# A change to a kernel

A Trainium2 kernel in raw Bass. Each change is traced through the code before it is run; then its result is given, and at the end why.

## The inputs

From the reference program:

~~~python
D_MODEL = 1024
BATCH = 1
SEQ = 256
DEPTH = 2
HEAD_DIM = 64
HEADS_PER_MIXER = 4
N_MIXERS = 4
N_HEADS = N_MIXERS * HEADS_PER_MIXER
MIX_WIDTH = N_HEADS * HEAD_DIM
QKV_WIDTH = 3 * HEADS_PER_MIXER * HEAD_DIM
Q_BLOCK = 128
IDX_HEADS = 8
IDX_DIM = 64
DSA_TOPK = 256
DILATED_PAIRS = ((128, 1), (512, 4), (2048, 16))
MOBA_BLOCK = 256
MOBA_TOPK = 3
N_ALIBI_MIXERS = 3
N_ALIBI_HEADS = N_ALIBI_MIXERS * HEADS_PER_MIXER
ALIBI_MAX_EXP = 8.0
N_IN = N_MIXERS * QKV_WIDTH + IDX_HEADS * IDX_DIM + IDX_DIM + IDX_HEADS
D_FF = 2816
N_EXPERTS = 8
TOP_K_EXPERTS = 2
D_FF_EXPERT = 3584
EXPERT_BLOCK = 128
NORM_EPS = 1e-6
ADA_INIT_SCALE = 0.5
kernel_name = "hybrid_sb_dsa_dilated_moba_moe_block"
_drawn_inputs = setup_inputs
def setup_inputs(seed: int = 0) -> dict:
    key = jax.random.key(seed)
    ks = jax.random.split(key, 17)
    n_dense = (DEPTH + 1) // 2
    n_moe = DEPTH // 2
    f32 = jnp.float32
    def nrm(k, shape, fan_in):
        return jax.random.normal(k, shape, f32) * fan_in ** -0.5
    def gain(k, shape):
        return 1.0 + 0.02 * jax.random.normal(k, shape, f32)
    return {
        'x': jax.random.normal(ks[0], (BATCH, SEQ, D_MODEL), f32),
        'c': jax.random.normal(ks[1], (BATCH, D_MODEL), f32),
        'w_ada': nrm(ks[2], (DEPTH, D_MODEL, 6 * D_MODEL), D_MODEL) * ADA_INIT_SCALE,
        'b_ada': 0.02 * jax.random.normal(ks[3], (DEPTH, 6 * D_MODEL), f32),
        'g_mix': gain(ks[4], (DEPTH, D_MODEL)),
        'w_in': nrm(ks[5], (DEPTH, D_MODEL, N_IN), D_MODEL),
        'g_heads': gain(ks[6], (DEPTH, N_HEADS, HEAD_DIM)),
        'w_out': nrm(ks[7], (DEPTH, MIX_WIDTH, D_MODEL), MIX_WIDTH),
        'g_ffn': gain(ks[8], (DEPTH, D_MODEL)),
        'w_ff_gate': nrm(ks[9], (n_dense, D_MODEL, D_FF), D_MODEL),
        'w_ff_up': nrm(ks[10], (n_dense, D_MODEL, D_FF), D_MODEL),
        'w_ff_down': nrm(ks[11], (n_dense, D_FF, D_MODEL), D_FF),
        'w_router': nrm(ks[12], (n_moe, D_MODEL, N_EXPERTS), D_MODEL),
        'w_exp_gate': nrm(ks[13], (n_moe, N_EXPERTS, D_MODEL, D_FF_EXPERT), D_MODEL),
        'w_exp_up': nrm(ks[14], (n_moe, N_EXPERTS, D_MODEL, D_FF_EXPERT), D_MODEL),
        'w_exp_down': nrm(ks[15], (n_moe, N_EXPERTS, D_FF_EXPERT, D_MODEL), D_FF_EXPERT),
        'g_final': gain(ks[16], (D_MODEL,)),
    }
def setup_inputs(seed=0):
    import zlib
    import numpy as np
    out = dict(_drawn_inputs(seed))
    spreads = {}
    factors = {'g_heads': 3.708, 'g_ffn': 3.318, 'g_final': 2.875}
    for name, (base, spread) in spreads.items():
        noise = np.random.default_rng([zlib.crc32(name.encode()), seed]).standard_normal(out[name].shape)
        drawn = base * np.exp(spread * noise) if base else spread * noise
        out[name] = jnp.asarray(drawn.astype(out[name].dtype))
    for name, factor in factors.items():
        out[name] = (out[name] * factor).astype(out[name].dtype)
    return out
~~~

## The kernel

This version passes the check below. Parts that the changes do not touch are left out, as marked.

~~~python
from contextlib import ExitStack
import numpy as np
import concourse.bass as bass
from concourse import mybir
F32 = mybir.dt.float32
I32 = mybir.dt.int32
U32 = mybir.dt.uint32
ALU = mybir.AluOpType
ACT = mybir.ActivationFunctionType
AX_X = mybir.AxisListType.X
P = 128
T = 256
D = 1024
KC = D // P
DEPTH = 2
HD = 64
NH = 4
MIX = 4
QKV = 3 * NH * HD
IH = 8
# ... lines 21 to 25 left out
CW = 512
# ... lines 27 to 37 left out
SQ = P + T
ALIBI = 12
C_IDENT, C_ONES = 0, P
C_FOLD = 2 * P
# ... lines 42 to 49 left out
STICK, SPARSE, DILATED, LOCAL = range(MIX)
SEQ = (STICK, DILATED, LOCAL, SPARSE)
SLOPE_NO = {SPARSE: 0, DILATED: 1, LOCAL: 2}
TOPK_STEPS = DSA_K // 8
def plan(l):
    late = iter(range(4, 10) if l == 0 else range(9, ADA))
    out = []
    def add(*steps):
        out.extend(steps)
# ... lines 59 to 68 left out
    def ada():
        add(*[("ada", i) for what, i in out if what == "sum" and ("ada", i) not in out])
    def head(n, lo, hi):
        if lo <= n < hi:
            add(("score", n))
        if lo <= n - 2 < hi:
            add(("turn", n - 2))
        if lo <= n - 3 < hi:
            add(("pv", n - 3))
            if (n - 3) % NH == NH - 1:
                add(("out", 1 + (n - 3) // NH))
    if l == 0:
        proj(0)
        ada_sum()
        proj(1, 2, 3)
    else:
        ada_sum()
# ... lines 86 to 91 stand in the diff
            proj(6 + t)
    ada_sum()
    proj(9, 10)
    ada()
# ... lines 96 to 129 left out
    ada()
    head(8, 0, B1)
    proj(22)
    head(9, 0, B1)
    ada_sum()
# ... lines 135 to 142 stand in the diff
    if g < 5:
        return ("idxq" if g < 4 else "idxkw", l, 0)
    s, t = divmod(g - 5, 5)
    return ("qk" if t < 4 else "v", l, SEQ[s])
def stream():
    out = [("ada", 0, i) for i in range(4)]
    for l in range(DEPTH):
        for what, n in PLANS[l]:
            key = {"proj": lambda: group_key(l, n), "sum": lambda: ("ada", l, n)}.get(what, lambda: None)()
# ... lines 152 to 154 left out
        if l == 0:
            rest = [("ada", 0, 10), ("ada", 0, 11)] + [("ada", 1, i) for i in range(9)]
# ... lines 157 to 162 left out
PLANS = [plan(l) for l in range(DEPTH)]
STREAM = stream()
BASE = len(STREAM)
SHIFT = -BASE % SLOTS
# ... lines 167 to 172 stand in the diff
    out = []
    while i < len(STREAM) and STREAM[i][0] == "ada":
        out.append(STREAM[i])
        i += 1
    return out
ADA_ORDER = [k for k in STREAM if k[0] == "ada"]
ADA_NO = {k: n for n, k in enumerate(ADA_ORDER)}
CAPS = (64, 96, 160)
UNITS = {1: [("half", 0)], 2: [("half", 0), ("quarter", 64)], 3: [("wide", 0), ("quarter", 128)],
# ... lines 182 to 210 left out
def build(nc, x, c, w_ada, b_ada, g_mix, w_in, g_heads, w_out, g_ffn, w_ff_gate, w_ff_up, w_ff_down,
          w_router, w_exp_gate, w_exp_up, w_exp_down, g_final, ctab_in, btab_in, out):
    with ExitStack() as ctx:
        def sb(name, shape, dt=F32):
            return ctx.enter_context(nc.sbuf_tensor(name, shape, dt))
        def sem(name):
            return ctx.enter_context(nc.semaphore(name))
# ... lines 218 to 220 left out
        xs = sb("xs", [P, 2, D])
        xn = sb("xn", [P, 2, D])
        hT = sb("hT", [P, KC, T])
# ... lines 224 to 232 left out
        st = sb("st", [P, 64])
# ... lines 234 to 241 left out
        qkT = part(2 * 4 * T).rearrange("p (b t n) -> p b t n", b=2, t=4)
# ... lines 243 to 246 left out
        sc = part(2 * SQ).rearrange("p (b n) -> p b n", b=2)
        selm = part(SQ)
        zb = part(NH * SQ).rearrange("p (h n) -> p h n", h=NH)
        eb = part(NH * SQ).rearrange("p (h n) -> p h n", h=NH)
        relu = zb[:, 0:2]
# ... lines 252 to 257 stand in the diff
        mn = part(24).rearrange("p (b h) -> p b h", b=2)
        den = part(24).rearrange("p (b h) -> p b h", b=2)
        rden = part(24).rearrange("p (b h) -> p b h", b=2)
        At.at = 0
# ... lines 262 to 264 left out
        ys = part(2 * D).rearrange("p (q n) -> p q n", q=2)
        yacc = part(2 * D).rearrange("p (b n) -> p b n", b=2)
# ... lines 267 to 300 left out
        def expert_of(eng, r, last=NE - 1):
# ... lines 302 to 306 left out
        gfin = bt[:, 0:3, :].rearrange("p a n -> p (a n)")[:, 0:D]
        bank = [ctx.enter_context(nc.psum_tensor(f"bank{i}", [P, CW], F32)) for i in range(8)]
        full = [sem(f"full{i}") for i in range(SLOTS)]
        s_const, s_const2 = sem("const_in"), sem("late_const_in")
        s_tab, s_x, s_rows = sem("tables_in"), sem("x_in"), sem("rows_in")
        s_wr, s_gfin, s_out = sem("router_in"), sem("gfinal_in"), sem("out_done")
        setup_t, setup_c = sem("setup_transposed"), sem("setup_copied")
# ... lines 314 to 319 stand in the diff
        is_p, is_a, is_v = sem("index_scores"), sem("index_relu"), sem("index_sum")
        z_p, z_v, sp_r = sem("stick_scores"), sem("stick_scores_copied"), sem("stick_softplus")
        ze_a = sem("stick_exp_ln")
        suf_p, stT_v, stA_a = sem("stick_suffix"), sem("stick_log_weights"), sem("stick_weights")
        s_p, n_v, e_a = sem("scores"), sem("biased_scores"), sem("exponentials")
        pt_p, pt_c = sem("weights_transposed"), sem("weights_copied")
        o_p, o_v = sem("mixer_output"), sem("mixer_output_copied")
        hr_v, hq_a, on_v = sem("head_square_sums"), sem("head_roots"), sem("heads_normed")
        wo_p, x_v = sem("mixed"), sem("x_updated")
        gu_p, sg_a, h_v, y_p = sem("gate_up"), sem("silu"), sem("hidden"), sem("ffn_out")
        lgt_p, lgt_v, wr_v = sem("router_parts"), sem("router_parts_copied"), sem("router_weights_spread")
        r_p, r_v, r_a, route_v = sem("router_product"), sem("router_step"), sem("router_exp"), sem("routed")
        sel_v, gat_p, xall_a, xsT_v = sem("one_hots"), sem("gathered"), sem("gathered_a"), sem("expert_tokens")
        full_g = [sem(f"gate_in{i}") for i in range(KP)]
        full_u = [sem(f"up_in{i}") for i in range(KP)]
        full_d = [sem(f"down_in{i}") for i in range(3)]
        g_used, u_used, d_used = sem("gate_pieces_used"), sem("up_pieces_used"), sem("down_pieces_used")
        eg_p, eu_p, esg_a, eh_v = sem("expert_gate"), sem("expert_up"), sem("expert_silu"), sem("expert_hidden")
        et_p, et_a, ey_p = sem("expert_hidden_t"), sem("expert_hidden_t_copied"), sem("expert_out")
        selg_v, sgt_p, sgt_a = sem("scatter_weights"), sem("scatter_transposed"), sem("scatter_matrix")
        ys_a, ys_v, sct_p = sem("expert_out_copied_a"), sem("expert_out_copied_v"), sem("scattered")
        yzero_v, yacc_v = sem("banks_cleared"), sem("y_summed")
        dv, fin_a, fin_v = sem("vector_chain"), sem("final_act"), sem("final_ready")
        ident = ct[:, C_IDENT:C_IDENT + P]
        ones = ct[:, C_ONES:C_ONES + P]
        fold = ct[:, C_FOLD:C_FOLD + 32]
# ... lines 346 to 353 left out
        def released(key):
            kind, l, i = key
            turn = SEQ.index(i) if kind in ("qk", "v") else 0
            return {"ada": (ada_p, ADA_NO.get(key, 0) + 1), "idxq": (proj_p, 25 * l + 4), "idxkw": (proj_p, 25 * l + 5),
# ... lines 358 to 360 left out
        def released_by(lo, hi):
            return [released(key) for key in STREAM[-SLOTS:] if PLACE[key][0] * KC * CW < hi
                    and (PLACE[key][0] + 1) * KC * CW > lo]
        def done(n, i):
            return i + 1 if i < ITEMS[n] - 1 else 4
        def share(n, i):
# ... lines 367 to 372 stand in the diff
            return (min(FF, (j + 1) * CW) - j * CW) // P
        block = ctx.enter_context(nc.Block())
        @block.sync
        def _(sp):
            def source(key):
                kind, l, i = key
                kview = lambda w, a, b: w[:, a:b].rearrange("(c p) n -> p c n", p=P)
                if kind == "ada":
                    return kview(w_ada[l], i * CW, (i + 1) * CW), slot(key, CW)
                if kind == "idxq":
                    return kview(w_in[l], MIX * QKV, MIX * QKV + CW), slot(key, CW)
# ... lines 384 to 397 left out
            def gate_bias(l, kind):
                a = (3 * kind + 2) * D
                sp.dma_start(gates[:, kind, :], b_ada[l:l + 1, a:a + D].to_broadcast([P, D])).then_inc(s_gbias, 16)
            later = [0, 1]
            def load(key):
                s, u = PLACE[key]
                n = STREAM.index(key)
                if n >= SLOTS:
                    old = STREAM[n - SLOTS]
                    sp.wait_ge(*released(old))
                    if later == [0, 1] and old[0] == "ffg" or later == [1] and old[:2] == ("idxq", 1):
                        kind = later.pop(0)
                        sp.wait_ge(x_v, 4 * kind + 4)
                        gate_bias(1, kind)
                src, dst = source(key)
                sp.dma_start(dst, src).then_inc(full[s], 16)
# ... lines 414 to 419 left out
            for n, key in enumerate(STREAM):
                load(key)
                if n == 1:
                    sp.dma_start(xs[:, :, :], x[0].rearrange("(b p) n -> p b n", p=P)).then_inc(s_x, 16)
# ... lines 424 to 438 left out
            for J in range(NE * ES):
# ... lines 440 to 462 left out
                sp.dma_start(ed[:, 6, :], rows_of(w_exp_down, j0 + 3 * P, P, 0, D)).then_inc(full_d[2], 16)
            sp.wait_ge(n_v, DEPTH * ALIBI)
            sp.dma_start(gfin, g_final.rearrange("(a n) -> a n", a=1).to_broadcast([P, D])).then_inc(s_gfin, 16)
            for b in range(2):
                sp.wait_ge(fin_v, b + 1)
                sp.dma_start(out[0, b * P:(b + 1) * P, :], xn[:, b, :]).then_inc(s_out, 16)
            sp.wait_ge(s_out, 32)
        @block.tensor
        def _(pe):
# ... lines 472 to 482 left out
            def ada_early(i):
# ... lines 484 to 486 left out
                for t in range(4):
                    last = mm(bank[2][:, t:t + 1], early[i % 2][:, t * P:(t + 1) * P], fold[:, 0:1], start=True, stop=True)
                last.then_inc(ada_p, 1)
            def ada(key):
# ... lines 491 to 495 left out
                else:
                    for q in range(4):
                        last = mm(bank[2][32 * q:32 * q + 32, 0:4], fold,
# ... lines 499 to 515 stand in the diff
            def group(G):
                if G >= 2:
                    pe.wait_ge(proj_c, G - 1)
                return bank[G % 2]
            pe.wait_ge(s_const, 16)
            pe.wait_ge(s_rows, 80)
            nc.tensor.transpose(bank[4][:, 0:P], rows[:, :], ident)
            nc.tensor.transpose(bank[4][:, P:P + 24], rows2[:, :], ident[0:24, 0:24]).then_inc(setup_t, 1)
# ... lines 524 to 532 left out
            for l in range(DEPTH):
# ... lines 534 to 536 left out
                def project(g):
                    key = group_key(l, g)
                    arrived(pe, key)
                    o = group(25 * l + g)
                    if key[0] == "idxkw":
                        w = slot(key, HD + IH)
# ... lines 543 to 552 stand in the diff
                            for k in range(KC):
                                last = mm(o[:, b * T:(b + 1) * T], hT[:, k, b * P:(b + 1) * P], w[:, k, :],
                                          start=(k == 0), stop=(k == KC - 1))
                    else:
                        w = slot(key, CW)
                        t = g if key[0] == "idxq" else (g - 5) % 5
                        for k in range(KC):
                            last = mm(o[:, 0:T], w[:, k, t * P:(t + 1) * P], hT[:, k, :], start=(k == 0), stop=(k == KC - 1))
                    last.then_inc(proj_p, 1)
                def half(h):
# ... lines 563 to 568 stand in the diff
                    if h >= 4:
                        pe.wait_ge(is_a, IH * l + h - 3)
                    o = bank[4 + h % 4]
                    mm(o[:, 0:P], iq[half(h), h // 2, 0:P], ik[half(h), 0:P], start=True, stop=True)
                    mm(o[:, P:SQ], iq[half(h), h // 2, P:T], ik[half(h), :], start=True, stop=True).then_inc(is_p, 1)
                def stick_scores(h):
                    pe.wait_ge(is_a, IH * l + 5 + h)
                    pe.wait_ge(proj_c, 25 * l + 9)
                    q, k = qkT[half(h), 0, h // 2, :], qkT[half(h), 0, 2 + h // 2, :]
                    mm(bank[4 + h][:, 0:T], k[:, 0:P], q, start=True, stop=True)
                    mm(bank[4 + h][:, T:SQ], k[:, P:T], q[:, P:T], start=True, stop=True).then_inc(z_p, 1)
                def stick_sums(h):
                    if h == 0 and l == 0:
                        pe.wait_ge(s_const2, 16)
                    pe.wait_ge(sp_r, NH * l + h + 1)
# ... lines 584 to 587 left out
                    mm(o[:, T:SQ], ct[:, C_NEGTRI:C_NEGTRI + P], eb[:, h, T:SQ], start=True, stop=True).then_inc(suf_p, 1)
                def pv(m, h, wt, o):
                    v = values(m)
                    mm(o[:, h * HD:(h + 1) * HD], wt[:, 0:P], v[:, 0, h * HD:(h + 1) * HD], start=True, stop=True)
                    dst = o[:, T + h * HD:T + (h + 1) * HD]
                    mm(dst, wt[:, P:T], v[:, 0, h * HD:(h + 1) * HD], start=True, stop=False)
                    return mm(dst, wt[:, T:SQ], v[:, 1, h * HD:(h + 1) * HD], start=False, stop=True)
                def out_bank(m):
                    if 4 * l + m:
                        pe.wait_ge(o_v, 4 * l + m)
                def stick_out():
                    pe.wait_ge(proj_c, 25 * l + 10)
                    for h in range(NH):
                        pe.wait_ge(stA_a, NH * l + h + 1)
                        if h == 0:
# ... lines 603 to 620 stand in the diff
                    if n >= 2:
                        pe.wait_ge(pt_c, N - 1)
                    for t in range(3):
                        last = nc.tensor.transpose(bank[6 + n % 2][:, t * P:(t + 1) * P],
                                                   ex[:, n % 2, t * P:(t + 1) * P], ident)
                    last.then_inc(pt_p, 1)
                def apply(n):
                    m, h = 1 + n // NH, n % NH
                    pe.wait_ge(pt_c, ALIBI * l + n + 1)
                    if h == 0:
                        pe.wait_ge(proj_c, 25 * l + 10 + 5 * m)
                        out_bank(m)
                    pv(m, h, pt[:, n % 2, :], bank[3]).then_inc(o_p, 1)
                for what, n in PLANS[l]:
                    if what == "proj":
# ... lines 636 to 641 stand in the diff
                        stick_scores(n)
                    elif what == "suf":
                        stick_sums(n)
# ... lines 645 to 651 stand in the diff
                        apply(n)
                turn(norm_no(l, 1))
                turned(norm_no(l, 1))
                for b in range(2):
                    for hf in range(2):
                        if b == 0:
                            arrived(pe, ("wout", l, hf))
                        w = slot(("wout", l, hf), CW)
                        for k in range(KC):
                            last = mm(bank[4 + 2 * hf + b][:, :], hT[:, k, b * P:(b + 1) * P], w[:, k, :],
# ... lines 662 to 702 left out
            for k in range(KC):
                g = k % 4
                last = mm(bank[0][32 * g:32 * g + 32, 0:T], wr4[:, k, :], hT[:, k, :],
# ... lines 706 to 708 left out
            for b in range(2):
                last = mm(bank[1][:, b * NE:(b + 1) * NE], lgT[:, b * P:(b + 1) * P], fold[:, 0:NE], start=True, stop=True)
            last.then_inc(r_p, 1)
            pe.wait_ge(sel_v, 1)
            mm(bank[1][:, 0:NE], ct[:, C_TRIU:C_TRIU + P], chosen[:, 0, :], start=True, stop=True)
            mm(bank[1][:, NE:2 * NE], ones, chosen[:, 0, :], start=True, stop=False)
# ... lines 715 to 722 stand in the diff
                                  sel[:, b, h * T:(h + 1) * T], start=(b == 0), stop=(b == 1))
                    if k % 2:
                        last.then_inc(gat_p, 1)
            def hidden(r, J, n, i, a, unit, c=0):
# ... lines 727 to 858 left out
            def scatter(r, n):
                tiles = range(2 if n > 2 else 1)
                for hf in range(2):
                    pe.wait_ge((ys_a, ys_v)[hf], r + 1)
# ... lines 863 to 874 left out
            with nc.Fori(0, NE, engines=PE, head_slot={PE[0]: 0}) as r:
                pe.wait_ge(xsT_v, r + 1)
                which = class_of(pe, r)
# ... lines 878 to 888 left out
        def _(ve):
            ts, tt, stt = nc.vector.tensor_scalar, nc.vector.tensor_tensor, nc.vector.scalar_tensor_tensor
            ttr = nc.vector.tensor_tensor_reduce
            count = {}
            def signal(ins, s):
                ins.then_inc(s, 1)
                count[s.name] = count.get(s.name, 0) + 1
            def own(s):
                ve.wait_ge(s, count[s.name])
            def then(ins):
                signal(ins, dv)
                own(dv)
# ... lines 901 to 944 left out
            def ada_take_all(keys):
                while taken[0] <= ADA_NO[keys[-1]]:
                    ada_take(ADA_ORDER[taken[0]])
                    taken[0] += 1
            def ada(keys, wait=True):
                for key in keys:
                    if ADA_NO[key]:
                        ada_take_all([ADA_ORDER[ADA_NO[key] - 1]])
                    ada_sum(key)
                if wait and keys:
                    ada_take_all(keys)
# ... lines 956 to 970 stand in the diff
                        w = which // 2
                        ins = ts(hT[:, k, :], src, acol[:, l, w, k:k + 1],
                                 mcol[:, l, 24 * w + k:24 * w + k + 1], ALU.mult, ALU.add)
                    signal(ins, tr_v)
            def add_to_x(kind, hf, b, n):
                tmp = zb.rearrange("p h n -> p (h n)")[:, (n % 2) * CW:(n % 2 + 1) * CW]
                own(ada_c)
                if count.get(x_v.name, 0) > 1:
                    ve.wait_ge(x_v, count[x_v.name] - 1)
                then(tt(tmp, bank[4 + 2 * hf + b][:, :], gates[:, kind, hf * CW:(hf + 1) * CW], ALU.mult))
                part = xs[:, b, hf * CW:(hf + 1) * CW]
                signal(tt(part, part, tmp, ALU.add), x_v)
# ... lines 983 to 996 left out
            def biased(l, n):
                N = ALIBI * l + n
                ve.wait_ge(s_p, N + 1)
                if N == 0:
                    ve.wait_ge(s_tab, 16)
                if n >= 2:
                    ve.wait_ge(e_a, N - 1)
# ... lines 1004 to 1010 left out
            def weights_out(l, n):
                ve.wait_ge(pt_p, ALIBI * l + n + 1)
# ... lines 1013 to 1015 left out
            def head_sums(m, o):
                own(o_v)
                then(tt(sq, o, o, ALU.mult))
                signal(nc.vector.tensor_reduce(st[:, 8:40].rearrange("p (b a) -> p b a", b=2)[:, :, m * NH:(m + 1) * NH],
                                               sq.rearrange("p b (a d) -> p b a d", d=HD), AX_X, ALU.add), hr_v)
            def mixer_out(l, s):
                m = SEQ[s]
                dst = xn[:, :, m * T:(m + 1) * T]
                ve.wait_ge(o_p, 13 * l + 1 + NH * s)
# ... lines 1025 to 1027 left out
                    return
                hh = slice(NH * (s - 1), NH * s)
                then(nc.vector.reciprocal(rden[:, :, hh], den[:, :, hh]))
                signal(tt(dst.rearrange("p b (h d) -> p b h d", h=NH),
# ... lines 1032 to 1037 stand in the diff
                    own(is_v)
                elif l == 0:
                    ve.wait_ge(s_const2, 16)
                before = sc[:, 0, :] if h else ct[:, C_CAUSAL:C_CAUSAL + SQ]
                r = relu[:, h % 2, :]
                stt(sc[:, 0, 0:P], r[:, 0:P], iw[:, 0, h:h + 1], before[:, 0:P], ALU.mult, ALU.add)
                signal(stt(sc[:, 0, P:SQ], r[:, P:SQ], iw[:, 1, h:h + 1], before[:, P:SQ], ALU.mult, ALU.add), is_v)
            def top8(t):
                if t == 0:
                    own(is_v)
                a, b = sc[:, t % 2, :], sc[:, 1 - t % 2, :]
                for lo, hi in ((0, P), (P, SQ)):
# ... lines 1050 to 1053 left out
            for l in range(DEPTH):
# ... lines 1055 to 1057 left out
                for what, n in PLANS[l]:
# ... lines 1059 to 1065 left out
                    elif what == "z":
                        ve.wait_ge(z_p, NH * l + n + 1)
# ... lines 1068 to 1072 left out
                    elif what == "sp":
                        own(z_v)
                        ve.wait_ge(ze_a, 3 * l + 3)
                        for h in range(NH):
                            signal(stt(eb[:, h, :], zb[:, h, :], 0.0, eb[:, h, :], ALU.max, ALU.add), sp_r)
                    elif what == "suf":
                        own(sp_r)
                        ve.wait_ge(suf_p, NH * l + n + 1)
                        signal(tt(zb[:, n, :], zb[:, n, :], bank[4 + n][:, 0:SQ], ALU.add), stT_v)
                    elif what == "score":
                        biased(l, n)
                    elif what == "turn":
# ... lines 1085 to 1097 stand in the diff
                    signal(nc.vector.tensor_copy(wr4.rearrange("p c (a e) -> p c a e", e=NE),
                                                 wr.unsqueeze(2).to_broadcast([P, KC, 4, NE])), wr_v)
                for n in range(4):
                    ve.wait_ge(wo_p, 4 * l + n + 1)
                    add_to_x(0, n % 2, n // 2, n)
                    if n == 2:
                        norm(2 * l + 1, 0)
                own(x_v)
                norm(2 * l + 1, 1)
                turned(norm_no(l, 2))
                if l == 0:
                    n = 0
                    for j in range(FJ):
                        if j >= 2:
                            ve.wait_ge(y_p, j - 1)
                        for t in range(ff_tiles(j)):
# ... lines 1114 to 1116 left out
                            if t % 2 == 0:
                                ada(ada_after(l, ("ffu", 0, j))[t // 2:t // 2 + 1], wait=False)
# ... lines 1119 to 1138 left out
            signal(tt(chosen, oh[:, :, 0, :], oh[:, :, 1, :], ALU.add), sel_v)
            signal(tt(gt[:, :, 0], top[:, :, 1], top[:, :, 0], ALU.subtract), r_v)
            own(sel_v)
# ... lines 1142 to 1146 left out
            for n in range(3):
                then(tt(first[:, n + 1, 4:12], first[:, n, 4:12], first[:, n, 4 - (1 << n):12 - (1 << n)], ALU.add))
            starts = first[:, 3, 4:12]
            then(tt(pos[:, :, 0:NE], cum, starts.unsqueeze(1).to_broadcast([P, 2, NE]), ALU.add))
# ... lines 1151 to 1169 stand in the diff
                then(stt(total, sums, float(cap), total, ALU.is_gt, ALU.add))
            signal(nc.vector.memset(route, 0.0), dv)
            signal(nc.vector.memset(pos[:, :, NE:NE + 1], 0.0), dv)
            signal(nc.vector.memset(gate[:, :, NE:NE + 1], 0.0), dv)
            own(dv)
            then(stt(rank[:, 0, :], total, float(2 * NE), ct[:, C_IOTA:C_IOTA + NE], ALU.mult, ALU.subtract))
            then(ts(rank[:, 0, 0:1], rank[:, 0, 0:1], float(10 * NE), None, ALU.add))
# ... lines 1177 to 1179 left out
            then(tt(rank[:, 1, :], rank[:, 1, :], rank[:, 0, :], ALU.add))
            then(ts(rank[:, 1, :], rank[:, 1, :], 1.0 / (2 * NE), None, ALU.mult))
# ... lines 1182 to 1224 left out
            def step(J, n):
                i = 0
                for kind, _ in UNITS[n]:
                    for c in range(2 if kind == "wide" else 1):
# ... lines 1229 to 1232 left out
                        tt(hs[rows_, i % 2, 0:n_], sg[rows_, i % 2, 0:n_], o[rows_, 0:n_], ALU.mult).then_inc(eh_v, share(n, i))
# ... lines 1234 to 1257 left out
            with ve.Fori(0, NE) as r:
                which = class_of(ve, r)
# ... lines 1260 to 1265 left out
                for hf in range(2):
                    for b in range(2):
                        ve.wait_ge(sct_p, 4 * r + 2 * hf + b + 1)
                        y_ = yacc[:, b, hf * CW:(hf + 1) * CW]
                        tt(y_, y_, bank[(2, 6)[hf] + b][:, :], ALU.add).then_inc(yacc_v, 1)
# ... lines 1271 to 1276 left out
            own(x_v)
            ve.wait_ge(s_gfin, 16)
            for b in range(2):
                ve.wait_ge(sq_r, 9 + b)
                then(nc.vector.reciprocal(st[:, 4 + b:5 + b], st[:, 2 + b:3 + b]))
                stt(xn[:, b, :], xs[:, b, :], st[:, 4 + b:5 + b], gfin, ALU.mult, ALU.mult).then_inc(fin_v, 1)
        @block.scalar
        def _(ae):
            act = nc.scalar.activation
            eps, one = epst[:, 0:1], epst[:, 1:2]
            def norm(no, x_ready):
# ... lines 1288 to 1304 stand in the diff
                        w = which // 2
                        ins = act(hT[:, k, :], src, ACT.Identity, scale=acol[:, l, w, k:k + 1],
                                  bias=mcol[:, l, 24 * w + k:24 * w + k + 1])
                    ins.then_inc(tr_a, 1)
            def copied(l, g):
                G = 25 * l + g
                o = bank[G % 2]
                ae.wait_ge(proj_p, G + 1)
                if g < 4:
# ... lines 1314 to 1321 stand in the diff
                        ins = act(vAB[:, s] if s < 2 else vCD[:, s - 2], o[:, :].rearrange("p (b n) -> p b n", b=2), ACT.Copy)
                    else:
                        ins = act(qkT[:, s % 2, t, :], o[:, 0:T], ACT.Copy,
                                  scale=1.0 if t >= 2 else (-0.125 if s else 0.125))
                ins.then_inc(proj_c, 1)
            def exps(l, n):
                N = ALIBI * l + n
                ae.wait_ge(n_v, N + 1)
                if n >= 2:
                    ae.wait_ge(pt_p, N - 1)
                act(ex[:, n % 2, 0:P], neg[:, n % 2, 0:P], ACT.Exp, bias=mn[:, 0, n:n + 1], scale=-1.0,
                    accum_out=den[:, 0, n:n + 1])
                act(ex[:, n % 2, P:SQ], neg[:, n % 2, P:SQ], ACT.Exp, bias=mn[:, 1, n:n + 1], scale=-1.0,
                    accum_out=den[:, 1, n:n + 1]).then_inc(e_a, 1)
# ... lines 1336 to 1342 stand in the diff
                        copied(l, n)
                    elif what == "is":
                        ae.wait_ge(is_p, IH * l + n + 1)
                        if n >= 2:
                            ae.wait_ge(is_v, IH * l + n - 1)
                        act(relu[:, n % 2, :], bank[4 + n % 4][:, 0:SQ], ACT.Relu).then_inc(is_a, 1)
                    elif what == "ln":
                        ae.wait_ge(z_v, NH * (l + 1))
                        act(eb[:, :, :], zb[:, :, :], ACT.Abs).then_inc(ze_a, 1)
                        ae.wait_ge(ze_a, 3 * l + 1)
                        act(eb[:, :, :], eb[:, :, :], ACT.Exp, scale=-1.0).then_inc(ze_a, 1)
                        ae.wait_ge(ze_a, 3 * l + 2)
                        act(eb[:, :, :], eb[:, :, :], ACT.Ln, bias=one).then_inc(ze_a, 1)
# ... lines 1356 to 1367 stand in the diff
                        ae.wait_ge(gu_p, n + 1)
                        if n >= 2:
                            ae.wait_ge(h_v, n - 1)
                        act(fsg[:, n % 2, :], bank[n % 2][:, 0:T], ACT.Silu).then_inc(sg_a, 1)
            ae.wait_ge(r_v, 1)
            act(gt[:, :, 1], gt[:, :, 0], ACT.Exp).then_inc(r_a, 1)
            for h in range(2):
                for g in (1, 3):
                    ae.wait_ge(gat_p, 4 * h + g + 1)
# ... lines 1377 to 1380 left out
            def silu(J, n, i):
                if i == ITEMS[n] - 1:
                    ae.wait_ge(g_used, 4 * J + 4)
                else:
                    ae.wait_ge(eg_p, 3 * J + (i + 1 if i < ITEMS[n] - 2 else 3))
# ... lines 1386 to 1392 left out
            def turned_hidden(J, n, i, u, c, o):
                kind = UNITS[n][u][0]
                ae.wait_ge(et_p, 4 * J + done(n, i))
# ... lines 1396 to 1427 left out
            def scatter_matrix(r, n):
                tiles = 2 if n > 2 else 1
                ae.wait_ge(sgt_p, r + 1)
                act(selgT[:, 0:tiles, :].rearrange("p q n -> p (q n)"), bank[1][:, 0:tiles * T], ACT.Copy).then_inc(sgt_a, 1)
            def expert_end(r, n):
                ae.wait_ge(d_used, 3 * ES * r + 3 * ES)
# ... lines 1434 to 1437 left out
                if n in (2, 3):
                    s0, q = (64, 0) if n == 2 else (0, 1)
                    for c in (0, 1):
                        ins = act(ys[s0:s0 + 32, q, c * T:(c + 1) * T], bank[6][32 * c:32 * c + 32, 0:T], ACT.Copy)
                elif n == 4:
                    ins = act(ys[:, 1, 0:CW], bank[6][:, :], ACT.Copy)
                ins.then_inc(ys_a, 1)
            ae.wait_ge(route_v, 1)
            with ae.Fori(0, NE) as r:
                which = class_of(ae, r)
                for n in range(1, 5):
                    with ae.If(which == n):
                        scatter_matrix(r, n)
# ... lines 1451 to 1457 stand in the diff
    names = ["x", "c", "w_ada", "b_ada", "g_mix", "w_in", "g_heads", "w_out", "g_ffn", "w_ff_gate", "w_ff_up",
             "w_ff_down", "w_router", "w_exp_gate", "w_exp_up", "w_exp_down", "g_final"]
    nc = bacc.Bacc("TRN2", target_bir_lowering=False, num_devices=1)
# ... lines 1461 to 1463 left out
    args.append(nc.dram_tensor("out", (1, T, D), F32, kind="ExternalOutput").ap())
# ... lines 1465 to 1467 left out
~~~

## The check

Each version is built for the chip and then run in the instruction-level simulator with its race detector on. The run must end, and the outputs must be finite and agree with the reference within bounds. A version can fail by a data race, a semaphore race, a deadlock, NaN or inf, wrong values, a read of memory that it has not written, or a refusal by the build. The simulator fills memory that was never written with NaN and refuses most reads of bytes that still belong to an earlier tile.

## Change 1, to the kernel above

~~~diff
--- before.py
+++ after.py
@@ -86,6 +86,7 @@
         proj(0, 1, 2, 3)
     ada()
     proj(4, 5)
+    add(("iw", 0))
     for t in range(4):
         add(("is", 2 * t), ("is", 2 * t + 1))
         if t < 3:
@@ -135,8 +136,11 @@
     proj(23)
     head(10, 0, B1)
     proj(24)
+    add(("roots", 0))
     ada()
     for n in range(B1, ALIBI + 3):
+        if n == ALIBI + 2:
+            add(("heads", 0))
         head(n, B1, ALIBI)
     return out
 def group_key(l, g):
@@ -167,6 +171,8 @@
 PLACE = {key: ((i + SHIFT) % SLOTS, (i + SHIFT) // SLOTS) for i, key in enumerate(STREAM)}
 FIRST_USE = {s: min(u for a, u in PLACE.values() if a == s) for s in range(SLOTS)}
 EARLY = 4
+LAST_HEADS = SEQ[-1]
+HEADS_ORDER = [m for m in range(MIX) if m != LAST_HEADS] + [LAST_HEADS]
 TURNS = (0, 1, 7, 2, 6, 3, 5, 4)
 def ada_after(l, at):
     i = STREAM.index(at) + 1
@@ -252,6 +258,7 @@
         neg = eb[:, 0:2]
         ex = eb[:, 2:4]
         pt = zb[:, 0:2]
+        iwT = zb[:, 2, 0:T]
         sq = zb[:, 2:4].rearrange("p h n -> p (h n)")[:, 0:2 * T].rearrange("p (b n) -> p b n", b=2)
         iw = part(16).rearrange("p (b h) -> p b h", b=2)
         v8 = part(8)
@@ -314,6 +321,7 @@
         cond_r = sem("cond_ready")
         row_p, row_c, s_gbias = sem("ada_rows"), sem("ada_rows_copied"), sem("gate_bias_in")
         acc_r, ada_p, ada_c = sem("ada_sums"), sem("ada_product"), sem("ada_copied")
+        iw_p = sem("index_weights")
         ss_r, sq_r, xn_r = sem("square_sums"), sem("root"), sem("xn_ready")
         tr_p, tr_v, tr_a = sem("transposed"), sem("transposed_copied_v"), sem("transposed_copied_a")
         proj_p, proj_c = sem("projected"), sem("projected_copied")
@@ -367,6 +375,10 @@
             return 1 if i < ITEMS[n] - 1 else 5 - ITEMS[n]
         def before_last(n, i):
             return 1 if i < ITEMS[n] - 2 else 5 - ITEMS[n]
+        def turn_bank(no, g):
+            return bank[4 + g] if no % 3 == 1 or no == 0 else bank[(0, 1, 4, 6)[g]]
+        def roots_of(lo, hi):
+            return st[:, 8:40].rearrange("p (b a) -> p b a", b=2)[:, :, lo:hi]
         def norm_no(l, which):
             return 3 * l + which
         def ff_tiles(j):
@@ -499,17 +511,23 @@
                                   folded.rearrange("p (t q) -> p q t", q=4)[:, q, :], start=True, stop=True)
                 last.then_inc(ada_p, 1)
             def turn(no):
-                if no % 3 != 1:
-                    pe.wait_ge(xn_r, 4 * (no // 3) + 2 * (no % 3 == 2) + 2)
-                for g in range(4):
-                    if no % 3 == 1:
-                        pe.wait_ge(on_v, MIX * (no // 3) + g + 1)
-                    for cc in range(2):
-                        for b in range(2):
-                            ch = 2 * g + cc
-                            last = nc.tensor.transpose(bank[4 + g][:, cc * T + b * P:cc * T + (b + 1) * P],
-                                                       xn[:, b, ch * P:(ch + 1) * P], ident)
-                    last.then_inc(tr_p, 1)
+                l, which = no // 3, no % 3
+                for i in range(8):
+                    if which == 1:
+                        if i % 2 == 0:
+                            pe.wait_ge(on_v, MIX * l + i // 2 + 1)
+                        g, turns = HEADS_ORDER[i // 2], ((i % 2, 0), (i % 2, 1))
+                    else:
+                        b, g = divmod(i, 4)
+                        if g % 2 == 0:
+                            pe.wait_ge(xn_r, 8 * l + 4 * (which == 2) + 2 * b + g // 2 + 1)
+                        turns = ((0, b), (1, b))
+                    for cc, b in turns:
+                        ch = 2 * g + cc
+                        last = nc.tensor.transpose(turn_bank(no, g)[:, cc * T + b * P:cc * T + (b + 1) * P],
+                                                   xn[:, b, ch * P:(ch + 1) * P], ident)
+                    if i % 2 if which == 1 else i >= 4:
+                        last.then_inc(tr_p, 1)
             def turned(no):
                 pe.wait_ge(tr_v, 4 * (no + 1))
                 pe.wait_ge(tr_a, 4 * (no + 1))
@@ -543,10 +561,10 @@
                         for k in range(KC):
                             for half in (0, 64):
                                 mm(o[half:half + HD, 0:T], w[:, k, 0:HD], hT[:, k, :], start=(k == 0), stop=(k == KC - 1))
-                        for b in range(2):
-                            for k in range(KC):
-                                last = mm(o[:, T + b * IH:T + (b + 1) * IH], hT[:, k, b * P:(b + 1) * P],
-                                          w[:, k, HD:HD + IH], start=(k == 0), stop=(k == KC - 1))
+                        for k in range(KC):
+                            g_ = 32 * (k % 4)
+                            last = mm(o[g_:g_ + 32, T:2 * T], w[:, k, HD + IH - 32:HD + IH], hT[:, k, :],
+                                      start=(k < 4), stop=(k >= 4))
                     elif key[0] == "v":
                         w = slot(key, T)
                         for b in range(2):
@@ -563,6 +581,13 @@
                     return slice(HD * (h % 2), HD * (h % 2) + HD)
                 def values(s):
                     return vAB[:, s] if s < 2 else vCD[:, s - 2]
+                def index_weights():
+                    pe.wait_ge(proj_c, 25 * l + 5)
+                    out_bank(0)
+                    for b in range(2):
+                        last = mm(bank[3][:, b * IH:(b + 1) * IH], iwT[:, b * P:(b + 1) * P], fold[:, 32 - IH:32],
+                                  start=True, stop=True)
+                    last.then_inc(iw_p, 1)
                 def index_scores(h):
                     if h == 0:
                         pe.wait_ge(proj_c, 25 * l + 5)
@@ -603,18 +628,21 @@
                             out_bank(0)
                         last = pv(0, h, zb[:, h, :], bank[3])
                     last.then_inc(o_p, 1)
-                def score(n):
-                    m, h = 1 + n // NH, n % NH
-                    N = ALIBI * l + n
+                def scores(n):
+                    m = 1 + n // NH
                     pe.wait_ge(proj_c, 25 * l + 9 + 5 * m)
                     if n >= 2:
-                        pe.wait_ge(n_v, N - 1)
+                        pe.wait_ge(n_v, ALIBI * l + n)
                     else:
                         pe.wait_ge(stT_v, NH * (l + 1))
-                    o = bank[4 + n % 2]
-                    q, k = qkT[half(h), m % 2, h // 2, :], qkT[half(h), m % 2, 2 + h // 2, :]
-                    mm(o[:, 0:P], q[:, 0:P], k[:, 0:P], start=True, stop=True)
-                    mm(o[:, P:SQ], q[:, P:T], k, start=True, stop=True).then_inc(s_p, 1)
+                    for part_ in range(2):
+                        for h in (n % NH, n % NH + 1):
+                            o = bank[4 + h % 2]
+                            q, k = qkT[half(h), m % 2, h // 2, :], qkT[half(h), m % 2, 2 + h // 2, :]
+                            if part_:
+                                mm(o[:, P:SQ], q[:, P:T], k, start=True, stop=True).then_inc(s_p, 1)
+                            else:
+                                mm(o[:, 0:P], q[:, 0:P], k[:, 0:P], start=True, stop=True)
                 def turn_weights(n):
                     N = ALIBI * l + n
                     pe.wait_ge(e_a, N + 1)
@@ -636,6 +664,8 @@
                         project(n)
                     elif what == "ada":
                         ada(("ada", l, n))
+                    elif what == "iw":
+                        index_weights()
                     elif what == "is":
                         index_scores(n)
                     elif what == "z":
@@ -645,7 +675,8 @@
                     elif what == "pva":
                         stick_out()
                     elif what == "score":
-                        score(n)
+                        if n % 2 == 0:
+                            scores(n)
                     elif what == "turn":
                         turn_weights(n)
                     elif what == "pv":
@@ -715,8 +746,8 @@
             mm(bank[1][:, NE:2 * NE], ct[:, C_TRIU:C_TRIU + P], chosen[:, 1, :], start=False, stop=True)
             mm(bank[1][:, 2 * NE:3 * NE], ones, chosen[:, 0, :], start=True, stop=False)
             mm(bank[1][:, 2 * NE:3 * NE], ones, chosen[:, 1, :], start=False, stop=True).then_inc(r_p, 1)
-            pe.wait_ge(sel_v, 2)
             for h in range(2):
+                pe.wait_ge(sel_v, 2 + h)
                 for k in range(KC):
                     for b in range(2):
                         last = mm(bank[4 * h + k // 2][:, k % 2 * T:(k % 2 + 1) * T], xn[:, b, k * P:(k + 1) * P],
@@ -956,15 +987,17 @@
             def norm(no, b):
                 ve.wait_ge(sq_r, 2 * no + b + 1)
                 then(nc.vector.reciprocal(st[:, 4 + b:5 + b], st[:, 2 + b:3 + b]))
-                signal(ts(xn[:, b, :], xs[:, b, :], st[:, 4 + b:5 + b], None, ALU.mult), xn_r)
+                for hf in range(2):
+                    half = slice(hf * CW, (hf + 1) * CW)
+                    signal(ts(xn[:, b, half], xs[:, b, half], st[:, 4 + b:5 + b], None, ALU.mult), xn_r)
             def turned(no):
                 l, which = no // 3, no % 3
                 if which != 1:
                     own(ada_c)
-                for k in (0, 1, 4, 5):
+                for k in (0, 1, 4, 2) if which == 1 else (0, 1, 4, 5):
                     g = k // 2
-                    ve.wait_ge(tr_p, 4 * no + g + 1)
-                    src = bank[4 + g][:, (k % 2) * T:(k % 2 + 1) * T]
+                    ve.wait_ge(tr_p, 4 * no + (HEADS_ORDER.index(g) if which == 1 else g) + 1)
+                    src = turn_bank(no, g)[:, (k % 2) * T:(k % 2 + 1) * T]
                     if which == 1:
                         ins = ts(hT[:, k, :], src, cols[:, 128 + 8 * l + k:129 + 8 * l + k], None, ALU.mult)
                     else:
@@ -1032,6 +1065,9 @@
                           bank[3][:, :].rearrange("p (b h d) -> p b h d", b=2, h=NH),
                           rden[:, :, hh].unsqueeze(3).to_broadcast([P, 2, NH, HD]), ALU.mult), o_v)
                 head_sums(m, dst)
+            def heads_normed(m):
+                o = xn[:, :, m * T:(m + 1) * T].rearrange("p b (a d) -> p b a d", d=HD)
+                signal(tt(o, o, roots_of(m * NH, (m + 1) * NH).unsqueeze(3).to_broadcast([P, 2, NH, HD]), ALU.mult), on_v)
             def index_sum(l, h):
                 ve.wait_ge(is_a, IH * l + h + 1)
                 if h:
@@ -1085,13 +1121,19 @@
                         weights_out(l, n)
                     elif what == "out":
                         mixer_out(l, n)
-                ada_take_all([("ada", 1, 11) if l else ("ada", 0, 9)])
-                ve.wait_ge(hq_a, l + 1)
-                then(nc.vector.reciprocal(st[:, 8:40], st[:, 8:40]))
-                for m in range(MIX):
-                    o = xn[:, :, m * T:(m + 1) * T].rearrange("p b (a d) -> p b a d", d=HD)
-                    roots = st[:, 8:40].rearrange("p (b a) -> p b a", b=2)[:, :, m * NH:(m + 1) * NH]
-                    signal(tt(o, o, roots.unsqueeze(3).to_broadcast([P, 2, NH, HD]), ALU.mult), on_v)
+                    elif what == "heads":
+                        ada_take_all([("ada", 1, 11) if l else ("ada", 0, 9)])
+                        ve.wait_ge(hq_a, 2 * l + 1)
+                        for lo, hi in ((0, LAST_HEADS), (LAST_HEADS + 1, MIX)):
+                            part_ = roots_of(lo * NH, hi * NH)
+                            signal(nc.vector.reciprocal(part_, part_), dv)
+                        own(dv)
+                        for m in HEADS_ORDER[:-1]:
+                            heads_normed(m)
+                ve.wait_ge(hq_a, 2 * l + 2)
+                last_ = roots_of(LAST_HEADS * NH, (LAST_HEADS + 1) * NH)
+                then(nc.vector.reciprocal(last_, last_))
+                heads_normed(LAST_HEADS)
                 turned(norm_no(l, 1))
                 if l:
                     ve.wait_ge(s_wr, 16)
@@ -1151,19 +1193,19 @@
             then(tt(at, oh, pos[:, :, 0:NE].unsqueeze(2).to_broadcast([P, 2, 2, NE]), ALU.mult))
             then(nc.vector.tensor_reduce(place[:, 0], at, AX_X, ALU.add))
             then(ts(place[:, 1], place[:, 0], -float(T), None, ALU.add))
-            for k in range(2):
-                for h in range(2):
+            for h in range(2):
+                for k in range(2):
                     for b in range(2):
                         dst, p_ = sel[:, b, h * T:(h + 1) * T], place[:, h, b, k:k + 1]
                         if k:
                             ins = stt(dst, slots, p_, dst, ALU.is_equal, ALU.add)
                         else:
                             ins = ts(dst, slots, p_, None, ALU.is_equal)
-                        if (h, b) != (1, 1) or k == 0:
+                        if (k, b) != (1, 1):
                             signal(ins, dv)
-                if k == 0:
-                    own(dv)
-            signal(ins, sel_v)
+                    if k == 0:
+                        own(dv)
+                signal(ins, sel_v)
             signal(tt(pos[:, :, 0:NE], cum, chosen, ALU.mult), dv)
             then(ts(total, sums, float(CAPS[0]), 1.0, ALU.is_gt, ALU.add))
             for cap in CAPS[1:]:
@@ -1288,17 +1330,21 @@
                 if no in (2, 4):
                     act(st[:, 5 + no // 2:6 + no // 2], epst[:, 1:2], ACT.Sqrt)
                 for b in range(2):
-                    x_ready(b)
-                    act(xn[:, b, :], xs[:, b, :], ACT.Square, accum_out=st[:, b:b + 1]).then_inc(ss_r, 1)
-                    ae.wait_ge(ss_r, 2 * no + b + 1)
-                    act(st[:, 2 + b:3 + b], st[:, b:b + 1], ACT.Sqrt, bias=eps, scale=1.0 / D).then_inc(sq_r, 1)
+                    x_ready(2 * b)
+                    act(xn[:, b, 0:CW], xs[:, b, 0:CW], ACT.Square, accum_out=st[:, 40 + b:41 + b]).then_inc(ss_r, 1)
+                    ae.wait_ge(ss_r, 6 * no + 3 * b + 1)
+                    act(st[:, 42 + b:43 + b], st[:, 40 + b:41 + b], ACT.Identity, bias=eps, scale=1.0 / D).then_inc(ss_r, 1)
+                    x_ready(2 * b + 1)
+                    act(xn[:, b, CW:D], xs[:, b, CW:D], ACT.Square, accum_out=st[:, b:b + 1]).then_inc(ss_r, 1)
+                    ae.wait_ge(ss_r, 6 * no + 3 * b + 3)
+                    act(st[:, 2 + b:3 + b], st[:, b:b + 1], ACT.Sqrt, bias=st[:, 42 + b:43 + b], scale=1.0 / D).then_inc(sq_r, 1)
             def turned(no, scales):
                 l, which = no // 3, no % 3
                 ae.wait_ge(ada_c, ADA_NO[scales] + 1)
-                for k in (2, 3, 6, 7):
+                for k in (5, 6, 7, 3) if which == 1 else (2, 3, 6, 7):
                     g = k // 2
-                    ae.wait_ge(tr_p, 4 * no + g + 1)
-                    src = bank[4 + g][:, (k % 2) * T:(k % 2 + 1) * T]
+                    ae.wait_ge(tr_p, 4 * no + (HEADS_ORDER.index(g) if which == 1 else g) + 1)
+                    src = turn_bank(no, g)[:, (k % 2) * T:(k % 2 + 1) * T]
                     if which == 1:
                         ins = act(hT[:, k, :], src, ACT.Copy, scale=cols[:, 128 + 8 * l + k:129 + 8 * l + k])
                     else:
@@ -1314,8 +1360,7 @@
                     ins = act(iq[:, g, :], o[:, 0:T], ACT.Copy)
                 elif g == 4:
                     act(ik, o[:, 0:T], ACT.Copy)
-                    ins = act(iw.rearrange("p b h -> p (b h)"), o[:, T:T + 2 * IH], ACT.Copy,
-                              scale=float(HD ** -0.5 * IH ** -0.5))
+                    ins = act(iwT, o[:, T:2 * T], ACT.Copy)
                 else:
                     s, t = divmod(g - 5, 5)
                     if t == 4:
@@ -1336,7 +1381,7 @@
             ae.wait_ge(setup_c, 1)
             act(cond[:, :], cols[:, 144:152], ACT.Silu).then_inc(cond_r, 1)
             for l in range(DEPTH):
-                norm(2 * l, (lambda b: ae.wait_ge(x_v, 6 + 2 * b)) if l else (lambda b: ae.wait_ge(s_x, 16)))
+                norm(2 * l, (lambda i: ae.wait_ge(x_v, 5 + i)) if l else (lambda i: ae.wait_ge(s_x, 16)))
                 turned(norm_no(l, 0), ("ada", l, 3))
                 for what, n in PLANS[l]:
                     if what == "proj":
@@ -1356,12 +1401,23 @@
                     elif what == "suf":
                         ae.wait_ge(stT_v, NH * l + n + 1)
                         act(zb[:, n, :], zb[:, n, :], ACT.Exp).then_inc(stA_a, 1)
+                    elif what == "iw":
+                        ae.wait_ge(iw_p, l + 1)
+                        act(iw.rearrange("p b h -> p (b h)"), bank[3][:, 0:2 * IH], ACT.Copy,
+                            scale=float(HD ** -0.5 * IH ** -0.5))
+                    elif what == "roots":
+                        ae.wait_ge(hr_v, MIX * l + 3)
+                        for lo, hi in ((0, LAST_HEADS), (LAST_HEADS + 1, MIX)):
+                            part_ = roots_of(lo * NH, hi * NH)
+                            ins = act(part_, part_, ACT.Sqrt, bias=eps, scale=1.0 / HD)
+                        ins.then_inc(hq_a, 1)
                     elif what == "score":
                         exps(l, n)
                 ae.wait_ge(hr_v, MIX * (l + 1))
-                act(st[:, 8:40], st[:, 8:40], ACT.Sqrt, bias=eps, scale=1.0 / HD).then_inc(hq_a, 1)
+                last_ = roots_of(LAST_HEADS * NH, (LAST_HEADS + 1) * NH)
+                act(last_, last_, ACT.Sqrt, bias=eps, scale=1.0 / HD).then_inc(hq_a, 1)
                 turned(norm_no(l, 1), ("ada", l, 9))
-                norm(2 * l + 1, lambda b: ae.wait_ge(x_v, 8 * l + 2 + 2 * b))
+                norm(2 * l + 1, lambda i: ae.wait_ge(x_v, 8 * l + 1 + i))
                 turned(norm_no(l, 2), ("ada", l, 9))
                 if l == 0:
                     for n in range(FF // P):
@@ -1451,7 +1507,7 @@
                         with ae.Fori(0, ES) as s:
                             step(r * ES + s, n)
                         expert_end(r, n)
-            norm(4, lambda b: ae.wait_ge(x_v, 13 + b))
+            norm(4, lambda i: ae.wait_ge(x_v, 13 + i // 2))
 def kernel(**inputs):
     import concourse.bacc as bacc
     from concourse.bass_utils import run_bass_kernel_spmd
~~~

### Trace

1. The hunks in order.
 - Plan: adds `("iw",0)`, `("roots",0)`, `("heads",0)`.
 - Orders: `LAST_HEADS = SEQ[-1]` = SPARSE = 1; `HEADS_ORDER` = [0,2,3,1].
 - Buffers: `iwT = zb[:, 2, 0:T]`; semaphore `iw_p`; helpers `turn_bank`, `roots_of`.
 - PE `turn`: new order, and banks 0,1,4,6 for norms 2, 3 and 5.
 - PE `project`: idxkw weights come out transposed in four partition quadrants; `index_weights` folds them into bank 3.
 - PE `scores`: two heads at once in banks 4 and 5.
 - Router: `sel_v` is signalled per h, and PE waits 2+h.
 - DVE: `norm` signals `xn_r` twice per b; `turned` has new k lists; heads are normed in two parts.
 - ACT: split square sums in st columns 40..43; `iwT` and `iw` copies; roots in two parts; x_v waits per half.

2. Index weights, values. For k=0..7 the matmul writes `o[g_:g_+32, T:2*T]` with `w[:, k, HD + IH - 32:HD + IH]`. These are columns 40..71 of the 72-column slot, in bounds. k=0..3 start quadrants 0..3 and k=4..7 accumulate. Does a start clear ik's sum? It clears bits only, over bank × quadrant, by the Trainium skill's PSUM page, and ik's k loop has already ended, so its data stays. Row 32g+24+h holds head h's partial sum. `fold[:, 32 - IH:32]` picks columns 24..31. The contents of fold are in a left-out table; its use for the 32-row ada fold fits rows with p%32 equal to the column. The output is [128,8] per b, matching `iw` flattened as b,h, and the scale has moved to the second copy. Values hold.

3. Index weights, hazards. ACT writes `iwT` in group 4, then `proj_c` reaches 25l+5, which PE awaits. `iwT` is zb flat 768..1023. In layer 1, `tmp` of odd n covers 512..1023. Can an add still be reading it? ACT's layer-1 norm waited x_v 5..8 before any projection, and each x_v comes from the add that reads tmp. Closed. The `z` copy later writes zb[2] after z_p, whose matmuls follow the fold matmuls on PE, and matmuls complete in program order. relu uses only zb[0:2].

4. Bank 3. For l=1, `out_bank(0)` waits o_v≥4, which is layer 0's four mixer copies. For l=0 no wait exists; whether an earlier setup or row product uses bank 3 is in left-out lines. ACT copies `bank[3][:, 0:2*IH]` after iw_p≥l+1. PE's next bank-3 write in `stick_out` follows `proj_c >= 25l+10`, raised by a later ACT instruction on a strict FIFO engine. DVE reads `iw` after is_a, also raised by a later ACT instruction. The order is safe and contains no circular wait: iw needs group 4 copied and, for l=1, layer 0's mixer copies.

5. `xn_r`. Each norm now gives 4 counts, 8 per layer. Norm 0: b=0 waits 1,2 and b=1 waits 3,4. Norm 2: 5..8. Norm 3 (l=1): 9..12. Norm 5: 13..16. Half 0 covers chunks 0..3, so g=0,1 match it. `tr_p` is raised at i=4..7, once per g, when both b are done: 4 per norm.

6. New turn banks. At norm 2, `wo` results sit in banks 4,6 for b=0 and 5,7 for b=1. Can a transpose for b=0 overwrite an unread result? xn_r for b=0 follows adds n=0,1,2, so banks 4 and 6 have been read; the add still pending reads bank 7. Banks 0 and 1 held projections, and `apply(8)` waited proj_c≥25l+25. At norm 3, b=0's square roots need x_v≥6, so banks 4 and 6 are free if the left-out adds keep the same n order; gate and up results in banks 0,1 precede hidden values that the down products consumed. At norm 5 the argument is that of norm 2. Later users of banks 0,1 come after `turned`, which waits all tr_v and tr_a. `no == 0` keeps banks 4..7.

7. Heads turn. i=0..7 takes g=0,0,2,2,3,3,1,1, waiting on_v 4l+1..4l+4 in the same order in which DVE signals. DVE takes k=0,1,4,2 with tr_p offsets 1,1,2,4; ACT takes 5,6,7,3 with 2,3,3,4. Together they cover 0..7 once. Banks 4, 6 and 7 may be written early now: on_v can rise before `pv(11)`. PE reaches the turn only after `pt_c` 12, and DVE's biased copies precede its heads step. Closed.

8. Question: k=4 on DVE and k=5 on ACT both read bank 6, likewise k=2 and k=3 bank 5, on all partitions, and nothing orders the two. Formerly each bank had a single reading engine here. The PSUM page says even read against read on one bank × quadrant raises `PSUM_COLLISION` on silicon. There is no write, so the bytes themselves are not a memory race. Whether the simulator's detector counts two reads as a bank conflict is not shown. This stays an open risk.

9. Split square sums. Per b, ss_r gains 3 and per norm 6; waits are 6no+3b+1 and +3. st[40+b] is read after its Square. st[42+b] holds sum1/D+eps and serves as the bias [P,1] of the final Sqrt, whose input is sum2/D. The sum is right. st has 64 columns; other users of 40..43 are not printed. x_v waits: mixing gives 8l+1..8l+4, next layer 5..8, final 13,13,14,14. xn scratch is written after x_v≥8l+1, hence after a `wo` product and so after `turned(1)`; xn is no longer being read.

10. Paired scores. `if n % 2 == 0`: scores(0) fills banks 4,5 after stT_v; scores(2) waits n_v≥12l+2; scores(10) waits 12l+10. s_p rises for h then h+1, matching biased's N+1. Deadlock? scores(4) needs biased(3), which needs e_a≥2. DVE before it passes weights_out(0), whose turn PE issued at head(2). All lie before scores(4). The split B1 needs to be even: at `head(10, 0, B1)` followed by the second loop, pairs divide cleanly if B1 is 8, as the two-mixer split suggests; its definition is left out.

11. Roots. With B1=8, out 2 (s=2) is issued at head(10), so hr_v reaches 4l+3 before ACT's `roots` is required, and its providers precede it in the plan. ACT takes columns of m=0,2,3 while DVE's last reduce writes m=1's columns: disjoint. hq_a is 2l+1, then 2l+2. DVE's `heads` sits before head(14), after `ada()` on PE; its reciprocals are fenced by `own(dv)`, and mixers 0,2,3 are already in xn. The last mixer follows hr_v 4(l+1). No cycle.

12. Router. sel_v: 1 at chosen, 2 after h=0, 3 after h=1. For each h, k=0 writes are fenced by `own(dv)` before k=1 adds; the k=1,b=0 write precedes the signalling b=1 on the strict FIFO DVE queue. h=0 gathers into banks 0..3 and h=1 into 4..7. DVE still reads `cum` and `sums` afterwards, as the unchanged lines did after the old signal. Closed.

13. Weighing. No count, value or order fault is found in the printed lines. The main doubt is step 8's unordered reads of banks 5 and 6, followed by left-out users of bank 3 and st columns 40..43. The riskiest new write access is the early turn of b=0 into banks 4 and 6, closed by `xn_r` following x_v≥2. A pass is the likelier result; a reported bank conflict is the main alternative.

Verdict before the run: it passes the check (chance of passing: 79 in 100).

### Result

The version failed with a data race.

~~~text
PsumBankConflict: PSUM bank conflict (core 0): DVE READ(bank6) and the earlier Activation READ(bank6) both use PSUM bank 6, partitions 0-31, and nothing orders them: the earlier instruction is Activation instruction #83 and engine DVE is only synchronized with Activation instructions through #82.
Prior Instruction I-6273 : ACT Activation wait:S[transposed]>=6 out=[dt.float32@hT_set+1280:[[2048, 128], [1, 256]]] in=[dt.float32@bank6_set+256:[[512, 128], [1, 256]], 0, dt.float32@cols_set+133:[[152, 128], [1, 1]], 0] func=ActivationFunctionType.Copy  update:S[transposed_copied_a]++1
Current Instruction I-4682 : DVE TensorScalarPtr wait:S[transposed]>=6 out=[dt.float32@hT_set+1024:[[2048, 128], [1, 256]]] in=[dt.float32@bank6_set:[[512, 128], [1, 256]], dt.float32@cols_set+132:[[152, 128], [1, 1]]] op0=AluOpType.mult reverse0=False op1=AluOpType.bypass reverse1=False apply_transpose=False is_tensor_scalar_addr=False is_scalar_tensor_tensor=False is_tensor_tensor_scan=False negate_second_output=False  update:S[transposed_copied_v]++1
~~~

## Trying a fix

Step 8 of the trace found this fault. At `transposed>=6`, DVE's k=4 and Activation's k=5 both read bank6, and k=2 with k=3 repeats the slip in bank5. Each bank must again have one reading engine: pairs (4, 5) on DVE, (2, 3) on Activation, still in `HEADS_ORDER` readiness order.

~~~diff
--- before.py
+++ after.py
@@ -995,5 +995,5 @@
                 if which != 1:
                     own(ada_c)
-                for k in (0, 1, 4, 2) if which == 1 else (0, 1, 4, 5):
+                for k in (0, 1, 4, 5):
                     g = k // 2
                     ve.wait_ge(tr_p, 4 * no + (HEADS_ORDER.index(g) if which == 1 else g) + 1)
@@ -1342,5 +1342,5 @@
                 l, which = no // 3, no % 3
                 ae.wait_ge(ada_c, ADA_NO[scales] + 1)
-                for k in (5, 6, 7, 3) if which == 1 else (2, 3, 6, 7):
+                for k in (6, 7, 2, 3) if which == 1 else (2, 3, 6, 7):
                     g = k // 2
                     ae.wait_ge(tr_p, 4 * no + (HEADS_ORDER.index(g) if which == 1 else g) + 1)
~~~

For `which == 1` DVE now reads only banks 4 and 6, waiting for `tr_p` offsets 1 and 2; Activation reads only banks 7 and 5, at offsets 3 and 4. All eight chunks are still written once and both engines signal four times, so PE's waits stay right. No wait is added, and PE raises all four `tr_p` counts before it waits for `tr_v` and `tr_a`, so no cycle arises. The remaining risk is a later fault that the early stop hid: the new banks of norms 2, 3 and 5, or the split router signals. Chance of passing: 85 in 100.

The patched version passed the check.

The pass confirms that one reader per bank closes the reported conflict in bank 6. The patched version was not run on a chip. The patch cures the fault and adds no wait. Chunks 2 and 3, the last mixer's, are now both copied by ACT, where the change had split them between DVE and ACT. The bank 5 half was not tested alone, since the failing run stopped at bank 6.

## Why change 1 failed

The Trainium skill's PSUM page decides the case: two different engines on one bank × quadrant at the same time raise `PSUM_COLLISION`, reads against reads and disjoint columns included, and colliding readers mostly get wrong data. Before the change, the lists (0, 1, 4, 5) on DVE and (2, 3, 6, 7) on ACT gave each bank one reader in `turned`, so the copies there needed no wait between the two engines. On a chip the two reads would collide whenever they access the bank at the same time.

The trace in hindsight. Step 8 reached the exact pair and the second one in bank 5, with "nothing orders the two". It then left them as "an open risk", because it took as unsettled whether the detector counts two reads as a conflict. The PSUM page cited in that step includes reads against reads, and the run shows that the detector reports them.

Step 8 also treated the absence of a write as harmless to the bytes; the same page says colliding readers mostly get wrong data.

Step 7 is right that the two k lists cover 0..7 once, but that count does not show which engine reads each bank; step 8 had to ask it. Step 13 is false where it finds no order fault in the printed lines, since step 8 had named one, and it ranked the conflict below a pass although no printed line closed it. The patched version keeps the readiness order of `HEADS_ORDER` and changes only which engine copies chunks 2 and 5, so the four counts per engine stand. Recounting the thresholds in steps 5, 7 and 10 finds them right.

To carry over. When a change redistributes PSUM reads between ScalarE and VectorE, list the reading engine for each bank × quadrant. Two engines' accesses there that nothing orders, by a wait or a chain of waits, are a conflict even if both only read disjoint columns.
